# A change to a kernel

A Trainium2 kernel in raw Bass. Each change is traced through the code before it is run; then its result is given, and at the end why.

## The inputs

From the reference program:

~~~python
D_MODEL = 1024
BATCH = 1
SEQ = 512
DEPTH = 1
N_META = 16
BLOCK = 128
LEAD = BLOCK
FOX_HD = 64
FOX_HEADS = D_MODEL // FOX_HD
FOX_W = FOX_HEADS * FOX_HD
RET_HEADS = 4
RET_DK = D_MODEL // (2 * RET_HEADS)
RET_DV = 2 * RET_DK
RET_QK = RET_HEADS * RET_DK
RET_V = RET_HEADS * RET_DV
D_FF = ((8 * D_MODEL // 3 + 127) // 128) * 128
IN_SIZES = (FOX_W, FOX_W, FOX_W, FOX_HEADS, RET_QK, RET_QK, RET_V, RET_V, D_MODEL, D_MODEL)
N_IN = sum(IN_SIZES)
IN_SPLITS = [int(s) for s in np.cumsum(IN_SIZES)[:-1]]
EPS = 1e-6
GN_EPS = 1e-5
ROPE_BASE = 10000.0
FORGET_BIAS_INIT = 3.0
NEG = -1e30
_first_inputs = first_inputs
_narrow_inputs = first_inputs
CHUNK = 64
EPS_2 = 1e-5
N_BRANCH = 2
GMLP_BLOCK = 128
GMLP_WIDTH = 1024
GMLP_GROUPS = 8
GMLP_GDIM = GMLP_WIDTH // GMLP_GROUPS
SSM_INNER = 2 * D_MODEL
SSM_HEAD_DIM = 64
SSM_HEADS = SSM_INNER // SSM_HEAD_DIM
SSM_GROUPS = 4
SSM_HPG = SSM_HEADS // SSM_GROUPS
SSM_STATE = 128
SSM_CONV = 4
SSM_CHUNK = CHUNK
def setup_inputs(seed=0):
    out = dict(first_inputs(seed))
    for name, value in second_inputs(seed + 1).items():
        if name != "x":
            out[name + "_2"] = value
    for name, value in third_inputs(seed + 2).items():
        if name != "x":
            out[name + "_3"] = value
    return out
def setup_inputs(seed=0):
    import zlib
    import numpy as np
    out = dict(_drawn_inputs(seed))
    spreads = {}
    factors = {}
    for name, (base, spread) in spreads.items():
        noise = np.random.default_rng([zlib.crc32(name.encode()), seed]).standard_normal(out[name].shape)
        drawn = base * np.exp(spread * noise) if base else spread * noise
        out[name] = jnp.asarray(drawn.astype(out[name].dtype))
    for name, factor in factors.items():
        out[name] = (out[name] * factor).astype(out[name].dtype)
    return out
~~~

## The kernel

This version passes the check below. Parts that the changes do not touch are left out, as marked.

~~~python
from contextlib import ExitStack
import numpy as np
import concourse.bass as bass
from concourse import mybir
F32 = mybir.dt.float32
ALU = mybir.AluOpType
ACT = mybir.ActivationFunctionType
AX = mybir.AxisListType
P = 128
T = 512
META = 16
TM = T + META
# ... lines 13 to 55 left out
    def wait(self, n=None):
# ... lines 57 to 122 left out
class Kernel:
# ... lines 124 to 134 left out
        self.work = self.sb(ctx, "work", WORK)
        self.x_landed = [self.sems.take(16) for _ in range(KD)]
        self.gain_landed, self.tables_landed, self.constants = self.sems.take(16), self.sems.take(16 * 4), self.sems.take(1)
    def bank(self, b, width=T, rows=P, at=0):
        return self.ps[0:rows, b * T + at:b * T + at + width]
    def wide(self, b, width, rows=P):
        return self.bank(b, rows=rows) if width == T else self.ps[0:rows, b * T:(b + 2) * T].rearrange("p (h n) -> p h n", n=T)[:, :, 0:HALF]
# ... lines 142 to 145 left out
class TileNorm:
    def __init__(self, K, X, U, gain, eps, made, width=T, bank=6):
        self.K, self.X, self.U, self.gain, self.eps, self.made, self.width, self.first_bank = K, X, U, gain, eps, made, width, bank
# ... lines 149 to 172 left out
    def tile_act(self, act, c):
        act.wait_ge(*self.made(c + 1))
        act.activation(self.u(c), self.x(c), ACT.Copy, scale=self.gain(c)).then_inc(self.unscaled.h, 1)
# ... lines 176 to 194 left out
    def root_act(self, act):
        K, own = self.K, self.K.own_act.of(act)
        r = self.r() if self.width == T else split(self.r())
        act.wait_ge(*self.summed(1))
        own(act.activation(r, K.wide(self.first_bank, self.width), ACT.Ln, scale=1.0 / D, bias=K.eps[self.eps][:, :]))
        own.wait()
        act.activation(r, r, ACT.Exp, scale=-0.5).then_inc(self.rooted.h, 1)
class ScaledNorm(TileNorm):
# ... lines 203 to 209 left out
    def tile_act(self, act, c):
# ... lines 211 to 214 left out
        act.activation(self.u(c), self.x(c), ACT.Copy, scale=self.gain(c)).then_inc(self.unscaled.h, 1)
# ... lines 216 to 235 left out
class DoubleNorm(ScaledNorm):
# ... lines 237 to 241 left out
    def take_signals(self):
# ... lines 243 to 245 left out
        self.weighed, self.gained = take(1), take(1)
# ... lines 247 to 251 left out
        K = self.K
        gains = K.column["final_norm_w_2"], K.column["norm1_g_3"]
        dve.tensor_tensor(K.gains[:, :], *(K.vectors[:, at:at + KD] for at in gains), ALU.mult).then_inc(self.gained.h, 1)
    def tile_act(self, act, c):
# ... lines 256 to 262 left out
        act.activation(self.u(c), self.x(c), ACT.Copy, scale=self.K.gains[:, c:c + 1]).then_inc(self.unscaled.h, 1)
# ... lines 264 to 282 left out
    def root_act(self, act):
        K, own, r, second = self.K, self.K.own_act.of(act), self.first_r, self.second_r
        act.wait_ge(*self.summed(1))
        own(act.activation(r, K.bank(6), ACT.Ln, scale=1.0 / D, bias=K.eps[self.eps][:, :]))
# ... lines 287 to 290 left out
        act.wait_ge(*self.weighed(1))
# ... lines 292 to 294 left out
    def scale_dve(self, dve, done):
        K, own, first, second = self.K, self.K.own_dve.of(dve), self.first_r, self.second_r
        dve.wait_ge(*self.rooted(1))
        dve.wait_ge(*self.summed(2))
        dve.tensor_tensor(second, second, K.bank(7), ALU.mult).then_inc(self.weighed.h, 1)
# ... lines 300 to 306 left out
class FeedForward:
    BANK = {1: 6, 2: 0, 6: 1, 3: 2, 4: 3, 5: 4, 7: 5}
    UP_ORDER, DOWN_ORDER = (1, 2, 3, 6, 5, 7, 4), (1, 2, 6, 5, 7, 3, 4)
    def __init__(self, K, X, U, up, down, norm, width=T, conv=None, out=None):
        self.K, self.X, self.U, self.up, self.down, self.norm, self.width, self.conv, self.out = K, X, U, up, down, norm, width, conv, out
# ... lines 312 to 316 left out
        self.one, self.three, self.five, self.copied = (take(self.jobs) for _ in range(4))
# ... lines 318 to 324 left out
    def work(self, at, width=None):
# ... lines 326 to 348 left out
        K = self.K
# ... lines 350 to 366 left out
        K, own = self.K, self.K.own_pool.of(pool)
# ... lines 368 to 406 left out
        K, norm, up = self.K, self.norm, self.up
# ... lines 408 to 425 left out
        K, up = self.K, plan is self.up
# ... lines 427 to 449 left out
    def bank_free_pe(self, pe, j, m):
# ... lines 451 to 454 left out
        elif m == 1:
            pe.wait_ge(*self.copied(j))
# ... lines 457 to 510 left out
    def copy_act(self, act, j):
# ... lines 512 to 514 left out
        act.activation(self.m1(), self.banks(1, 1), ACT.Copy).then_inc(self.copied.h, 1)
# ... lines 516 to 545 left out
    def first_dve(self, dve):
        K, norm = self.K, self.norm
# ... lines 548 to 551 left out
        for i in range(2):
            raw = self.in_bank(self.work(self.c_at(0, i), self.width))
            dve.tensor_tensor(raw, K.wide(self.first_bank(i), self.width), self.in_bank(norm.r()), ALU.mult).then_inc(self.read_first.h, 1)
# ... lines 555 to 569 left out
    def three_dve(self, dve, j, at):
        dve.wait_ge(*self.copied(j + 1))
# ... lines 572 to 591 left out
        K, own = self.K, self.K.own_dve.of(dve)
# ... lines 593 to 600 left out
        before = [own(dve.tensor_scalar(acc[ct], raw[ct], weight[ct][0], vector(K, name_b)(channel[ct]), ALU.mult, ALU.add))
                  for ct in range(2)]
# ... lines 603 to 636 left out
    def put(self, width):
        at = self.top
        self.top += width
        assert self.top <= self.width, (self.top, self.width)
        return at
# ... lines 642 to 661 left out
        self.buf, self.pitch, self.start, self.stride, self.work, self.sums = buf, pitch, start, stride, work, sums
# ... lines 663 to 692 left out
class Sevens:
# ... lines 694 to 696 left out
    def __init__(self, K, plans, banks, sums_at, parts_at, made=None, after=None, by_token=()):
        self.K, self.banks, self.sums_at, self.parts_at, self.made = K, banks, sums_at, parts_at, made
        self.after, self.by_token = after, by_token
# ... lines 700 to 703 left out
        self.one, self.copied, self.three, self.read_three, self.five, self.read_five = (take(n) for _ in range(6))
# ... lines 705 to 717 left out
    def bank(self, x):
        return by(self.K.bank(self.banks[x]), self.H)
# ... lines 720 to 728 left out
        K, own = self.K, self.K.own_pool.of(pool)
# ... lines 730 to 806 left out
        K = self.K
# ... lines 808 to 829 left out
    def bank_free_pe(self, pe, j, m):
        if j == 0:
            self.after.bank_free_pe(pe, len(self.after.jobs), m)
        elif m == 1:
            pe.wait_ge(*self.copied(j))
# ... lines 835 to 845 left out
    def one_act(self, act, j):
# ... lines 847 to 851 left out
        act.activation(self.part(0), self.half_bank(1), ACT.Copy).then_inc(self.copied.h, 1)
    def three_dve(self, dve, j, c11):
        dve.wait_ge(*self.copied(j + 1))
# ... lines 855 to 861 left out
    def three_into_dve(self, dve, j, c11):
        dve.wait_ge(*self.copied(j + 1))
# ... lines 864 to 877 left out
    def held_dve(self, dve, j):
        p = self.parts_at
        dve.wait_ge(*self.copied(j + 1))
# ... lines 881 to 926 left out
class FirstMixer:
    def __init__(self, K, d, tables, X, U, plans, scratch, norm):
        self.K, self.d, self.tables, self.X, self.U, self.plans, self.scratch, self.norm = K, d, tables, X, U, plans, scratch, norm
# ... lines 930 to 936 left out
        work, at = K.work, lambda start: lambda i, p: start + i * 2 * T + p * HALF_BANK
        self.early = Sevens(K, [plans["fox_q"], plans["fox_v"]], (4, 5, 0, 1), self.early_sums_at,
                            (self.vbd, self.vbd + HALF_BANK, self.L + 2 * T, self.L + 2 * T + HALF_BANK), by_token=[plans["fox_v"]])
# ... lines 940 to 944 left out
    def places(self):
        A = self.A = Arena(self.K.work, WORK)
# ... lines 947 to 952 left out
        self.L, self.pt, self.ncb = A.put(3 * T), A.put(2 * T), A.put(2 * T)
# ... lines 954 to 965 left out
        self.kz, self.qx, self.st = self.L, self.L + T, self.L + 2 * T
        self.R, self.yn = self.pt, self.ncb
# ... lines 968 to 974 left out
        self.pts = (self.pt, self.pt + T, self.ga + 6 * T, self.ga + 7 * T)
        self.hot, self.line, self.bucket = self.L, self.pt, self.ncb
    def take_signals(self):
        K = self.K
        self.s = {name: K.sems.take(n) for name, n in dict(
# ... lines 980 to 983 left out
            scored=64, scaled=64, probs=64, turned=64, copied=64, weighed=16,
# ... lines 985 to 990 left out
        A, S, tb = self.A, self.s, self.tables
# ... lines 992 to 998 left out
        A, S, tb = self.A, self.s, self.tables
# ... lines 1000 to 1038 left out
        A, S, U = self.A, self.s, self.U
# ... lines 1040 to 1094 left out
        A, S = self.A, self.s
# ... lines 1096 to 1102 left out
        S = self.s
# ... lines 1104 to 1119 left out
        K, plan = self.K, self.plans["fox_f"]
# ... lines 1121 to 1131 left out
        K, A, S = self.K, self.A, self.s
# ... lines 1133 to 1135 left out
        pe.matmul(K.bank(2, rows=NSA_HEADS), A(self.bucket, NSA_HEADS, rows), A(self.hot + part * T, T, rows), start=True, stop=True)\
          .then_inc(S["line_made"].h, 1)
    def bias_line_dve(self, dve, part):
        K, A, S = self.K, self.A, self.s
# ... lines 1140 to 1142 left out
        K, A, S = self.K, self.A, self.s
# ... lines 1144 to 1157 left out
        K, S, U, plan = self.K, self.s, self.U, self.plans["fox_k"]
# ... lines 1159 to 1180 left out
        K, S = self.K, self.s
# ... lines 1182 to 1188 left out
        K, A, S = self.K, self.A, self.s
# ... lines 1190 to 1195 left out
        S = self.s
# ... lines 1197 to 1215 left out
        K, A, S, plan = self.K, self.A, self.s, self.plans["fox_v"]
# ... lines 1217 to 1232 left out
    def units(self):
        return [(p, h, i) for p in range(FOX_PAIRS) for i in reversed(range(NT)) for h in range(2)]
    def column(self, u):
        p, h, i = self.units()[u]
# ... lines 1237 to 1239 left out
    def attention_pe(self, pe, side):
        K, A, S = self.K, self.A, self.s
        units = self.units()
        n = len(units)
# ... lines 1244 to 1250 left out
        for s in range(n + 8):
# ... lines 1252 to 1262 left out
            if 2 <= s < n + 2:
                u = s - 2
                i = units[u][2]
                pe.wait_ge(*S["probs"](u + 1))
                if u:
                    pe.wait_ge(*S["copied"](u))
                for t in range(i + 1):
                    last = pe.transpose(K.bank(2, P, P, t * P), A(self.L + (u % 3) * T + t * P, P), K.ident[:, :])
# ... lines 1271 to 1276 left out
    def weigh_heads_pe(self, pe, first):
        A, S = self.A, self.s
        pe.wait_ge(*S["copied"](first + 4))
        pair = self.units()[first][0]
        if first % PAIR_UNITS == 0 and pair > 1:
            pe.wait_ge(*S["y_ready"](pair - 1))
        for u in (first, first + 2):
            i = self.units()[u][2]
            for t in range(i + 1):
                for h in range(2):
                    last = pe.matmul(self.pair_bank(pair)[half(h), i * P:(i + 1) * P], A(self.v + t * D + (2 * pair + h) * 64, 64),
                                     A(self.pts[(u + h) % 4] + t * P, P), start=u % PAIR_UNITS == 0 and t == 0, stop=False,
                                     skip_group_check=True)
        last.then_inc(S["weighed"].h, 1)
    def scores_pe(self, pe, s):
        K, A, S = self.K, self.A, self.s
        p, _, i = self.units()[s]
# ... lines 1294 to 1304 left out
        K, A, S = self.K, self.A, self.s
# ... lines 1306 to 1314 left out
        K, A, S = self.K, self.A, self.s
# ... lines 1316 to 1319 left out
        A, S = self.A, self.s
# ... lines 1321 to 1327 left out
        K, A, S = self.K, self.A, self.s
# ... lines 1329 to 1370 left out
        S, plan = self.s, self.plans[name]
# ... lines 1372 to 1374 left out
        before = dict(ret_q=0, ret_k=2)[name]
        return plan.done(at // 2) if at % 2 else S["side"](before + at // 2 + 1)
    def channel_tile_pe(self, pe, name, c, src, stride):
        K, S, plan = self.K, self.s, self.plans[name]
# ... lines 1379 to 1390 left out
        K, S, U = self.K, self.s, self.U
# ... lines 1392 to 1425 left out
        S = self.s
# ... lines 1427 to 1439 left out
    def retention_pe(self, pe):
        K, A, S = self.K, self.A, self.s
# ... lines 1442 to 1444 left out
        for h in range(RET_HEADS):
# ... lines 1446 to 1449 left out
            else:
                pe.wait_ge(*S["y_ready"](8))
                pe.wait_ge(*S["scaled"](64))
                pe.wait_ge(*S["copied"](64))
# ... lines 1454 to 1487 left out
        S = self.s
# ... lines 1489 to 1503 left out
    def scalar(self, act):
        K, A, S, V = self.K, self.A, self.s, self.V
# ... lines 1506 to 1523 left out
        for j in range(4):
# ... lines 1525 to 1535 left out
            if j == 0:
                act.wait_ge(*S["cm_made"](1))
                act.activation(A(self.cm, FOX_HEADS * META), K.bank(2, FOX_HEADS * META), ACT.Copy).then_inc(S["cm_copied"].h, 1)
        for pair in range(2):
            act.wait_ge(*S["vm_made"](pair + 1))
            act.activation(by(A(self.vm + pair * T, T), 256), by(K.ps[:, 2 * T:4 * T], T)[:, :, 0:256], ACT.Copy).then_inc(S["vm_read"].h, 1)
# ... lines 1542 to 1556 left out
        S, r = self.s, self.key_inverse(n)
# ... lines 1558 to 1563 left out
    def attention_act(self, act):
        K, A, S = self.K, self.A, self.s
        units = self.units()
        n = len(units)
        ends = self.ends(self.early_tiles(), SIDE, 5)
        for s in range(n + 8):
# ... lines 1570 to 1573 left out
            if 2 <= s < n + 2:
                u = s - 2
                i = units[u][2]
                act.wait_ge(*S["turned"](u + 1))
                if u > 3:
                    act.wait_ge(*S["weighed"](u // 4))
                act.activation(A(self.pts[u % 4], (i + 1) * P), K.bank(2, (i + 1) * P), ACT.Copy).then_inc(S["copied"].h, 1)
            if s < n:
                c = self.column(s)
                Ls = A(self.L + (s % 3) * T, (units[s][2] + 1) * P)
                act.wait_ge(*S["scaled"](s + 1))
                act.activation(Ls, Ls, ACT.Exp, scale=-1.0, bias=A(self.stat_min + c, 1), accum_out=A(self.stat_sum + c, 1))\
# ... lines 1586 to 1588 left out
            if s >= PAIR_UNITS:
# ... lines 1590 to 1593 left out
                if rel == 1:
                    act.wait_ge(*S["meta_turned"](p))
                    act.activation(A(self.mt + ((p - 1) % 2) * P, P), K.bank(5, P), ACT.Copy).then_inc(S["meta_copied"].h, 1)
                if rel == 3:
                    act.wait_ge(*S["spread"](p))
                    act.activation(A(self.q + (p - 1) * T, T), K.bank(5), ACT.Copy).then_inc(S["spread_copied"].h, 1)
# ... lines 1600 to 1606 left out
    def early_side_act(self, act, name, at):
        K, A = self.K, self.A
# ... lines 1609 to 1611 left out
        if name == "ret_k":
            for h in range(2):
                last = act.activation(A(self.rk + at * TM + h * HALF, HALF), K.bank(6 + h, HALF), ACT.Copy)
# ... lines 1615 to 1617 left out
        elif name == "ret_q":
            last = act.activation(A(self.rq + at * T, T), K.bank(b), ACT.Copy)
        elif at[1] == 2:
            last = act.activation(A(self.rvm + at[0] * 256, 256, slice(0, META)), K.bank(b, 256, META), ACT.Copy)
        else:
            last = act.activation(A.strided(self.rv + 2 * at[1] * D + at[0] * 256, (D, 2), (1, 256)), by(K.bank(b), 256), ACT.Copy)
        last.then_inc(*self.side_read(place))
    def retention_act(self, act):
        K, A, S, V = self.K, self.A, self.s, self.V
        ends = self.late_ends(("one", "open"))
        act.wait_ge(*S["ret_loaded"](16 * 4))
        for h in range(RET_HEADS):
# ... lines 1630 to 1632 left out
            act.activation(A(self.kz, T), K.bank(0), ACT.Copy, scale=A(self.zeta + h, 1))
            rows = slice(0, META)
            act.activation(A(self.kzm, P, rows), K.bank(2, P, META), ACT.Copy, scale=A(self.zeta + 2 * RET_HEADS + h, 1, rows))\
# ... lines 1636 to 1643 left out
        A, S, V, D = self.A, self.s, self.V, self.side
# ... lines 1645 to 1665 left out
        K, A, S, V = self.K, self.A, self.s, self.V
# ... lines 1667 to 1706 left out
        A, S = self.A, self.s
# ... lines 1708 to 1712 left out
        K, A, S = self.K, self.A, self.s
# ... lines 1714 to 1730 left out
        K, A, S = self.K, self.A, self.s
# ... lines 1732 to 1743 left out
    def attention_dve(self, dve, own):
        K, A, S = self.K, self.A, self.s
        units = self.units()
        n = len(units)
# ... lines 1748 to 1754 left out
        for s in range(n + 8):
            p, rel = s // PAIR_UNITS, s % PAIR_UNITS
            if s < n:
                _, h, i = units[s]
# ... lines 1759 to 1769 left out
                dve.tensor_tensor_reduce(out=A(self.L + (s % 3) * T, w), in0=K.bank(s % 2, w), in1=A(self.row_at(p, h), w), scale=FOX_SCALE,
# ... lines 1771 to 1784 left out
    def meta_scores_dve(self, dve, own, p):
        K, A, S = self.K, self.A, self.s
# ... lines 1787 to 1790 left out
        four = dict(h=2, m=META)
        dve.scalar_tensor_tensor(out=mm.rearrange("p (i h m) -> p i (h m)", **four), in0=K.bank(5, P).rearrange("p (i h m) -> p i (h m)", **four),
# ... lines 1793 to 1800 left out
        A, S = self.A, self.s
# ... lines 1802 to 1805 left out
        A, S = self.A, self.s
# ... lines 1807 to 1815 left out
        A, S = self.A, self.s
# ... lines 1817 to 1821 left out
        K, A, S = self.K, self.A, self.s
# ... lines 1823 to 1836 left out
        K, A, S, V = self.K, self.A, self.s, self.V
# ... lines 1838 to 1887 left out
        S, D = self.s, self.side
# ... lines 1889 to 1909 left out
        A, S, D = self.A, self.s, self.outs
# ... lines 1911 to 1940 left out
class SecondMixer:
# ... lines 1942 to 1945 left out
        self.K, self.d, self.tables, self.X, self.U, self.plans, self.line, self.norm = K, d, tables, X, U, plans, sums, norm
# ... lines 1947 to 1957 left out
        work, at = K.work, lambda start: lambda i, p: start + i * 2 * T + p * HALF_BANK
# ... lines 1959 to 1966 left out
        A = self.A = Arena(self.K.work, WORK)
# ... lines 1968 to 1988 left out
    def take_signals(self):
        K = self.K
        self.s = {name: K.sems.take(n) for name, n in dict(
            loaded=16 * 5, w_loaded=16, spatial_loaded=16 * 3, cleared=1,
            rates=1, folded=1, logs=1, acum_ready=1, ended=1, turned_times=1, by_token=1, token_exps=1, end_ready=1, line_stored=16,
            ab0=16 * 8, ab1=16 * 8, first=4, read0=3, read1=3, read2=2, begun=16, convolved=16, ready=24, grouped=4, copied=4, masked=4,
# ... lines 1995 to 1999 left out
        A, S, tb, d = self.A, self.s, self.tables, self.d
# ... lines 2001 to 2008 left out
        A, S, d = self.A, self.s, self.d
# ... lines 2010 to 2036 left out
        S = self.s
# ... lines 2038 to 2057 left out
        K, S = self.K, self.s
# ... lines 2059 to 2107 left out
        K, S = self.K, self.s
# ... lines 2109 to 2152 left out
        S = self.s
# ... lines 2154 to 2169 left out
        K, A, S = self.K, self.A, self.s
# ... lines 2171 to 2180 left out
    def group_pe(self, pe, g):
        K, A, S = self.K, self.A, self.s
# ... lines 2183 to 2186 left out
        else:
            pe.wait_ge(*S["copied"](g))
# ... lines 2189 to 2194 left out
    def turn_pe(self, pe, j):
        K, A, S = self.K, self.A, self.s
# ... lines 2197 to 2199 left out
        else:
            pe.wait_ge(*S["copied"](SSM_GROUPS))
# ... lines 2202 to 2206 left out
        K, A, S = self.K, self.A, self.s
# ... lines 2208 to 2214 left out
        K, A, S = self.K, self.A, self.s
# ... lines 2216 to 2231 left out
        K, A, S = self.K, self.A, self.s
# ... lines 2233 to 2239 left out
        K, A, S = self.K, self.A, self.s
# ... lines 2241 to 2247 left out
        K, A, S = self.K, self.A, self.s
# ... lines 2249 to 2253 left out
        A, S = self.A, self.s
# ... lines 2255 to 2304 left out
        A, S = self.A, self.s
# ... lines 2306 to 2312 left out
        A, S = self.A, self.s
# ... lines 2314 to 2323 left out
        A, S = self.A, self.s
# ... lines 2325 to 2329 left out
    def scalar(self, act):
        K, A, S, V = self.K, self.A, self.s, self.V
# ... lines 2332 to 2347 left out
        for g in range(SSM_GROUPS):
            act.wait_ge(*S["grouped"](g + 1))
            act.activation(A(self.bt + g * T, T), K.bank(self.group_banks(g)[0]), ACT.Copy).then_inc(S["copied"].h, 1)
# ... lines 2351 to 2409 left out
        A, S = self.A, self.s
# ... lines 2411 to 2419 left out
        S = self.s
# ... lines 2421 to 2437 left out
        A, S = self.A, self.s
# ... lines 2439 to 2443 left out
        A, S = self.A, self.s
# ... lines 2445 to 2459 left out
        A, S = self.A, self.s
# ... lines 2461 to 2474 left out
        A, S = self.A, self.s
# ... lines 2476 to 2485 left out
        A, S = self.A, self.s
# ... lines 2487 to 2492 left out
        K, A, S = self.K, self.A, self.s
# ... lines 2494 to 2497 left out
        own(act.activation(r, K.bank(5), ACT.Ln, scale=1.0 / (4 * P), bias=A(self.eps, 1)))
# ... lines 2499 to 2776 left out
CW = 32
BUCKETS = 32
BIAS_W = T
HEAD = 64
LINES = 16
SCALE = HEAD ** -0.5
KK = CMP_BLOCK // 2
GATE_W = 3 * NSA_HEADS
RWKV_IN = 14
RWKV_TILES = 4
CHUNK = 64
CHUNKS = T // CHUNK
BLOCKS = 2 * NT
E_HALF = float(np.exp(-0.5))
BIG = 3e38
RWKV_ORDER = (12, 13, 4, 5, 0, 1, 6, 7, 2, 3, 8, 9, 10, 11)
class ThirdMixer:
    def __init__(self, K, d, tables, X, U, plans, scratch, norm):
        self.K, self.d, self.tables, self.X, self.U, self.plans, self.scratch, self.norm = K, d, tables, X, U, plans, scratch, norm
        self.V = lambda name: vector(K, name)
        self.places()
        self.take_signals()
        self.take_scan_signals()
        norm.first_r = self.A(self.tmp, T)
    def places(self):
        A = self.A = Arena(self.K.work, WORK)
        self.mixed = A.put(KD * T)
        self.r, self.k, self.v = (A.put(4 * T) for _ in range(3))
        self.low, self.glow = A.put(T), A.put(T)
        self.bonus = A.put(4 * T)
        self.ar = A.put(8 * T)
        self.bias = A.put(7 * 2 * T)
        self.w1, self.kv2, self.win = self.bias, self.bias + 4096, self.bias + 5120
        self.ks = self.bias + NSA_HEADS * BIAS_W
        self.q = A.put(4 * T)
        self.vv = A.put(2 * T + HEAD)
        self.L, self.pt = A.put(3 * T), A.put(2 * T)
        self.lc, self.ptc = A.put(8 * CW), A.put(2 * P)
        self.kc, self.vbd = A.put(2 * CW), A.put(8 * HEAD)
        self.hid_k, self.hid_v = A.put(2 * CMP), A.put(8 * CW)
        self.w2, self.b2k, self.b2v = A.put(2 * HEAD), A.put(HEAD), A.put(HEAD)
        self.kx = A.put(3 * HEAD)
        self.gates, self.gw, self.seen = A.put(NT * GATE_W), A.put(KD * GATE_W), A.put(1)
        self.ms, self.kms, self.ngain = A.put(48), A.put(1), A.put(3)
        self.stat_min, self.stat_sum = A.put(64), A.put(64)
        self.tail, self.cmp_stat = A.put(8), A.put(24)
        self.tmp = A.put(T)
# ... lines 2824 to 2830 stand in the diff
        A.top = self.bias + (-self.bias) % P
        self.si, self.rr = A.put(8 * T), A.put(8 * T)
        self.an, self.vn = A.put(4 * T), A.put(4 * T)
        A.top = max(A.top, nsa_top)
        self.starts, self.lora, self.centre = A.put(T), A.put(T), A.put(P)
        self.masks = self.tmp
        self.ends = A.put(RWKV_TILES * CHUNKS)
        self.eps = A.put(1)
        self.st = self.mixed + 4 * T
        self.be, self.ce = (self.low, self.lora), (self.starts, self.hid_k)
        self.g2 = self.k
        self.bn, self.cn = 0, 4 * T
    def take_signals(self):
        K = self.K
        self.s = {name: K.sems.take(n) for name, n in dict(
            const_a=16 * 4, const_b=16 * 6, bias_landed=16 * P // LINES, lora_landed=16 * 2, scan_landed=16,
            cleared=1, k_cleared=1, mix_weights=1,
            kv_laid=1, kv_scaled=2, windows=4, q_done=3, q_squared=4, q_means=1, q_rooted=1, q_scaled=4, q_turned=4, q_ready=4,
            k_done=2, kv_copied=4, k_means=1, k_rooted=1, k_scaled=1, k_turned=2, k_ready=2, gates_done=1, gates_read=2,
            hidden=2, activated=2, second=1, kc_means=1, kc_rooted=1, kc_scaled=1, kc_turned=1, kc_ready=2, vbd_ready=8,
            rw_done=14, rw_stay=14, rw_ready=14,
            low_ready=2, lora_done=4, lora_read=4, kk_squared=4, kk_summed=4, kk_rooted=4, summed_w=4, ex_ready=4, exps=4,
            kk_ready=4, ma_ready=4, r_ready=4, features=4, t1_ready=4, bonus_summed=4, bonus_copied=4, bonus_ready=4,
            scored=64, scaled=64, probs=64, weighted=64, turned=64, copied=64, weighed=16, y_copied=4,
            c_scored=4, c_biased=4, c_probs=4, c_weighted=4, c_turned=4, c_copied=4, c_weighed=4, c_cleared=1).items()}
    def take_scan_signals(self):
        K = self.K
        self.z = {name: K.sems.take(n) for name, n in dict(
            g2_landed=16, be_ready=4, v_turned=4, v_copied=4, bca_turned=4, bca_copied=4, scb=4, scb_masked=4, st_masked=4, ab_copied=4, rk_masked=4, scc=4, scc_masked=4,
            inv1=4, w0=4, w0_copied=4, l1=4, l1_copied=4, l2=4, l2_copied=4, l2_grown=4, l3=4, l3_copied=4, l3_grown=4, l4=4, l4_grown=4,
            m1=4, m1_copied=4, x16=4, m2=4, m2_grown=4, m3=4, m3_copied=4, x32=4, m4=4, m4_grown=4, gu=4, gu_copied=4,
            mt_copied=4, qt=4, qt_ready=4, fed=4, chained=24, state=28, y_started=4, y_done=4, y_copied=4,
            mean=4, squared=4, var=4, inverse=4, lifted=4, logged=2, gate=4, gate_copied=4,
            scaled=4, shifted=4, out=4, out_even=4).items()}
        self.made = K.sems.take(KD)
    def early_sync(self, sp):
        A, S, d, tb = self.A, self.s, self.d, self.tables
        sp.wait_ge(*self.norm.made(KD))
        sp.dma_start(by(A(self.gw, KD * GATE_W), GATE_W),
                       d["w_in_3"][0].rearrange("(k p) n -> p k n", p=P)[:, :, 1280:1280 + GATE_W]).then_inc(S["const_a"].h, 16)
        for i in range(2):
            sp.dma_start(by(A(self.w1 + i * KK * P, KK * P), P), d["cmp_w1_3"][0][i].rearrange("(k p) m -> p k m", p=P))\
                .then_inc(S["const_a"].h, 16)
        sp.dma_start(A(self.seen, 1), tb["cmp_seen"]).then_inc(S["const_a"].h, 16)
        for at, src in ((self.w2, d["cmp_w2_3"][0][0]), (self.w2 + HEAD, d["cmp_w2_3"][0][1])):
            sp.dma_start(A(at, HEAD), src).then_inc(S["const_b"].h, 16)
        for at, i in ((self.b2k, 0), (self.b2v, 1)):
# ... lines 2878 to 3054 left out
    def second_pe(self, pe):
# ... lines 3056 to 3058 left out
        pe.matmul(K.bank(2, HEAD, 2 * CMP), A(self.hid_k, 2 * CMP), A(self.w2, HEAD), start=True, stop=True)
# ... lines 3060 to 3066 left out
            .then_inc(S["kc_turned"].h, 1)
    def lora_pe(self, pe, t):
        K, A, S = self.K, self.A, self.s
        f = self.lora + t * P
        if t == 0:
            pe.wait_ge(*S["low_ready"](1))
            pe.wait_ge(*S["lora_landed"](16 * 2))
            pe.wait_ge(*S["k_ready"](2))
        else:
            pe.wait_ge(*S["lora_read"](t))
        pe.matmul(K.bank(0), A(f, P, half(0)), A(self.low, T, half(0)), start=True, stop=True)
        pe.matmul(K.bank(1), A(f, P, half(1)), A(self.low, T, half(1)), start=True, stop=True).then_inc(S["lora_done"].h, 1)
    def kk_sum_pe(self, pe, t):
        K, S = self.K, self.s
        pe.wait_ge(*S["kk_squared"](t + 1))
        if t == 0:
            pe.wait_ge(*S["kv_copied"](2))
        else:
            pe.wait_ge(*S["kk_rooted"](t))
        pe.matmul(K.bank(7), K.head_ones[:, :], self.feature_buffers(t)["sq"], start=True, stop=True).then_inc(S["kk_summed"].h, 1)
    def bonus_pe(self, pe, t):
        K, S = self.K, self.s
        pe.wait_ge(*S["t1_ready"](t + 1))
        if t == 0:
            pe.wait_ge(*S["activated"](2))
        elif t == 1:
            pe.wait_ge(*S["kc_ready"](2))
            pe.wait_ge(*S["vbd_ready"](8))
        else:
            pe.wait_ge(*S["bonus_copied"](t - 1))
        pe.matmul(K.bank(3 - t % 2), K.head_ones[:, :], self.feature_buffers(t)["t1"], start=True, stop=True)\
            .then_inc(S["bonus_summed"].h, 1)
    HALVES = ((3, 0), (2, 1))
    TILES = (3, 0, 2, 1)
    def units(self):
        return [(i, jj, j, g, br) for tiles in self.HALVES for jj in range(2) for g in range(NSA_GROUPS) for br in range(2)
                for j in (2 * jj, 2 * jj + 1) for i in tiles]
    def y_half(self, i, g, j):
        at = self.y_bank_of(i) * T + (2 * g + j // 2) * P
        return self.K.ps[half(j % 2), at:at + P]
    def y_bank_of(self, i):
        return {3: 4, 0: 5, 2: 7, 1: 4}[i]
    def attention_pe(self, pe):
        K, A, S = self.K, self.A, self.s
        units = self.units()
        n = len(units)
        pe.wait_ge(*S["k_ready"](2))
# ... lines 3114 to 3127 stand in the diff
                pe.wait_ge(*S["weighted"](u + 1))
                if u > 1:
                    pe.wait_ge(*S["copied"](u - 1))
                for t in range(i + 1):
                    last = pe.transpose(K.bank(2 + u % 2, P, P, t * P), A(self.Ls[u % 4] + t * P, P), K.ident[:, :])
                last.then_inc(S["turned"].h, 1)
            step = s % 16
            if s < n and step in (3, 9, 13):
                self.compressed_pe(pe, s // 16, (3, 9, 13).index(step))
    def weigh_four_pe(self, pe, units, four):
        K, A, S = self.K, self.A, self.s
        pe.wait_ge(*S["copied"](4 * four + 4))
        if four == 0:
            pe.wait_ge(*S["rw_ready"](14))
        elif four == 8:
            pe.wait_ge(*S["kk_rooted"](4))
            pe.wait_ge(*S["y_copied"](1))
        for tile in range(2):
            i, _, _, g, br = units[4 * four + tile]
# ... lines 3147 to 3153 stand in the diff
        K, A, S = self.K, self.A, self.s
        i = self.TILES[x]
        if part == 0:
            pe.wait_ge(*(S["c_copied"](x) if x else S["rw_ready"](14)))
            for j in range(4):
                last = pe.matmul(K.bank(6, 2 * CW, P, j * 2 * CW), A(self.q + j * T + i * P, P), A(self.kc, 2 * CW), start=True, stop=True)
            last.then_inc(S["c_scored"].h, 1)
        elif part == 1:
            pe.wait_ge(*S["c_weighted"](x + 1))
            for g in range(NSA_GROUPS):
                last = pe.transpose(K.bank(6, P, P, (2 + g) * P), A(self.lcs[x] + g * P, P), K.ident[:, :])
            last.then_inc(S["c_turned"].h, 1)
        else:
            pe.wait_ge(*S["c_copied"](x + 1))
            for g in range(NSA_GROUPS):
                for j in range(4):
                    last = pe.matmul(self.y_half(i, g, j), A(self.vbd + g * 256 + j * HEAD, HEAD), A(self.ptc + g * P, P),
                                     start=False, stop=True, skip_group_check=True)
            last.then_inc(S["c_weighed"].h, 1)
    def scalar(self, act):
        K, A, S, V = self.K, self.A, self.s, self.V
        plan = self.plans["nsa_in"]
        self.norm.root_act(act)
        for i in range(2):
            act.wait_ge(*S["kv_scaled"](i + 1))
            for par in range(2):
                for g in range(NSA_GROUPS):
                    last = act.activation(A(self.kv2 + i * T + g * 256, 256, half(par)),
                                          A(self.kv_raw + i * T, T, half(g))[:, par:T:2], ACT.Copy)
        last.then_inc(S["kv_laid"].h, 1)
        for t in range(NT):
            act.wait_ge(*(S["q_done"](t + 1) if t < NT - 1 else plan.done(2)))
            act.activation(A(self.q_raw + t * T, T), K.bank(2 + t), ACT.Copy)
            act.activation(A(self.sq_q + t * T, T), K.bank(2 + t), ACT.Square).then_inc(S["q_squared"].h, 1)
        for br in range(2):
            for b in range(2):
                bank = by(K.bank((6 if br == 0 else 0) + b), 256)
                act.wait_ge(*(S["k_done"](br + 1) if b == 0 else plan.done(3 + br)))
                at = b * 4 * P + br * P
                act.activation(A.blocks(self.k_raw + at, 2, 2 * P, P), bank[:, :, 0:P], ACT.Copy)
                act.activation(A.blocks(self.sq_k + at, 2, 2 * P, P), bank[:, :, 0:P], ACT.Square)
                act.activation(A.blocks(self.vv + at, 2, 2 * P, P), bank[:, :, P:2 * P], ACT.Copy).then_inc(S["kv_copied"].h, 1)
        act.wait_ge(*S["q_means"](1))
        act.activation(A(self.ms, 32), A(self.ms, 32), ACT.Sqrt).then_inc(S["q_rooted"].h, 1)
        act.wait_ge(*S["k_means"](1))
        act.activation(A(self.ms + 32, 16), A(self.ms + 32, 16), ACT.Sqrt).then_inc(S["k_rooted"].h, 1)
        act.wait_ge(*S["gates_done"](1))
# ... lines 3201 to 3203 left out
        for j in range(4):
            act.wait_ge(*S["q_turned"](j + 1))
            act.activation(A(self.q + j * T, T), K.bank(j), ACT.Copy, scale=V("q_norm_g_3")(0)).then_inc(S["q_ready"].h, 1)
# ... lines 3207 to 3210 left out
        for b in range(2):
            act.wait_ge(*S["k_cleared"](1))
            act.wait_ge(*S["k_turned"](b + 1))
            for g in range(NSA_GROUPS):
                last = act.activation(A(self.ks + (2 * g + b) * T, T, half(g)), K.bank(b)[half(g)], ACT.Copy,
# ... lines 3216 to 3219 left out
        act.activation(A(self.hid_k, 2 * CMP), K.bank(3, 2 * CMP), ACT.Gelu_apprx_tanh, bias=V("cmp_b1_3")(0)).then_inc(S["activated"].h, 1)
# ... lines 3221 to 3236 left out
        for g in range(NSA_GROUPS):
            act.activation(A(self.kc + g * CW, CMP, half(g)), K.ps[half(g), 2 * T + 256 + g * CMP:2 * T + 256 + (g + 1) * CMP], ACT.Copy,
# ... lines 3239 to 3256 left out
    def rwkv_stay_act(self, act, k):
        K, A, S = self.K, self.A, self.s
        for n in (2 * k, 2 * k + 1):
            tile = RWKV_ORDER[n]
            act.wait_ge(*self.rwkv_done(n))
            act.activation(A(self.r + tile * T, T), K.bank(4 + n % 3), ACT.Copy, scale=self.V("rwkv_mix")(RWKV_IN + tile))\
                .then_inc(S["rw_stay"].h, 1)
    def lora_act(self, act, t):
        K, S, V, f = self.K, self.s, self.V, self.feature_buffers(t)
        act.wait_ge(*S["lora_done"](t + 1))
        if t == 0:
            act.wait_ge(*S["q_turned"](4))
        elif t == 1:
            act.wait_ge(*S["k_turned"](2))
        else:
            act.wait_ge(*S["features"](t - 1))
            act.wait_ge(*S["ma_ready"](t - 1))
        act.activation(f["sg"], K.bank(0), ACT.Sigmoid, bias=V("w0_3")(t))
        act.activation(f["a"], K.bank(1), ACT.Sigmoid, bias=V("a0_3")(t)).then_inc(S["lora_read"].h, 1)
    def square_kk_act(self, act, t):
        S, f = self.s, self.feature_buffers(t)
        act.wait_ge(*S["rw_ready"](RWKV_ORDER.index(4 + t) + 1))
        if t > 1:
            act.wait_ge(*S["kk_ready"](t - 1))
        act.activation(f["sq"], self.A(self.k + t * T, T), ACT.Square, scale=self.V("k_k_3")(t)).then_inc(S["kk_squared"].h, 1)
    def root_kk_act(self, act, t):
        S, f = self.s, self.feature_buffers(t)
        act.wait_ge(*S["kk_summed"](t + 1))
        act.activation(f["sq"], self.K.bank(7), ACT.Sqrt).then_inc(S["kk_rooted"].h, 1)
    def exps_act(self, act, t):
        S, f = self.s, self.feature_buffers(t)
        act.wait_ge(*S["summed_w"](t + 1))
        if t:
            act.wait_ge(*S["r_ready"](t))
            act.wait_ge(*S["features"](t))
        act.activation(f["e_pos"], f["cl"], ACT.Exp, scale=-E_HALF)
        act.wait_ge(*S["ex_ready"](t + 1))
        act.activation(f["sg"], f["sg"], ACT.Exp, scale=-E_HALF)
        act.activation(f["cl"], f["cl"], ACT.Exp, scale=E_HALF).then_inc(S["exps"].h, 1)
    def bonus_act(self, act, t):
        S = self.s
        act.wait_ge(*S["bonus_summed"](t + 1))
        act.activation(self.A(self.bonus + t * T, T), self.K.bank(3 - t % 2), ACT.Copy).then_inc(S["bonus_copied"].h, 1)
    def attention_act(self, act):
        K, A, S = self.K, self.A, self.s
        units = self.units()
        n = len(units)
        for s in range(n + 3):
            if s >= 3:
# ... lines 3306 to 3314 stand in the diff
                act.wait_ge(*S["scaled"](s + 1))
                act.activation(Ls, Ls, ACT.Exp, scale=-1.0, bias=A(self.stat_min + s, 1), accum_out=A(self.stat_sum + s, 1))\
                    .then_inc(S["probs"].h, 1)
            step, x = s % 16, s // 16
            if s < n and step == 5:
                act.wait_ge(*S["c_biased"](x + 1))
                seen = by(A(self.lcs[x], 8 * CW), CW)[:, :, 0:8 * self.TILES[x] + 7]
                act.activation(seen, seen, ACT.Exp, scale=-SCALE).then_inc(S["c_probs"].h, 1)
            if s < n and step == 10:
                act.wait_ge(*S["c_turned"](x + 1))
# ... lines 3325 to 3331 stand in the diff
            self.copy_y_act(act, x)
    def copy_y_act(self, act, x):
        K, A, S = self.K, self.A, self.s
        i = self.TILES[x]
        act.wait_ge(*S["weighed"](8 * (x // 2) + 8))
        act.wait_ge(*S["c_weighed"](x + 1))
        act.activation(A.blocks(self.mixed + i * P, NT, T, P), by(K.bank(self.y_bank_of(i)), P), ACT.Copy).then_inc(S["y_copied"].h, 1)
    def vector(self, dve):
        K, A, S, V = self.K, self.A, self.s, self.V
        own = K.own_dve.of(dve)
        plan = self.plans["nsa_in"]
        self.norm.scale_dve(dve, plan.done(0))
        for i in range(2):
            dve.tensor_tensor(A(self.kv_raw + i * T, T), K.bank(i), self.norm.r(), ALU.mult).then_inc(S["kv_scaled"].h, 1)
        c = K.column["rwkv_mix"]
        dve.tensor_scalar(K.vectors[:, c + RWKV_IN:c + 2 * RWKV_IN], K.vectors[:, c:c + RWKV_IN], -1.0, 1.0, ALU.mult, ALU.add)\
           .then_inc(S["mix_weights"].h, 1)
        own(dve.tensor_scalar(A(self.ngain, 3), cols(K.vectors, K.column["k_norm_g_3"], 3), -1.0, None, ALU.mult))
        dve.wait_ge(*S["kv_laid"](1))
        for i in range(2):
            by_stride = A(self.kv2 + i * T, T).rearrange("p (g c b) -> p b g c", g=NSA_GROUPS, b=8)
            for a in range(2):
                pos = cols(K.vectors, K.column["cmp_pos_3"] + i * KK + a * 8, 8)
                dve.tensor_tensor(A(self.win + (i * KK + a * 8) * 2 * CMP, 8 * 2 * CMP).rearrange("p (b g c) -> p b g c", b=8, g=NSA_GROUPS),
                                  by_stride[:, :, :, a:a + CMP], pos.unsqueeze(2).unsqueeze(3).to_broadcast([P, 8, NSA_GROUPS, CMP]),
                                  ALU.add).then_inc(S["windows"].h, 1)
        self.norm.settle_dve(dve)
        for t in range(NT):
            dve.wait_ge(*S["q_squared"](t + 1))
            last = dve.tensor_reduce(A(self.ms + t * 8, 8), by(A(self.sq_q + t * T, T), HEAD), AX.X, ALU.add)
        own(last)
        own.wait()
        dve.tensor_scalar(A(self.ms, 32), A(self.ms, 32), 1.0 / HEAD, 1e-6, ALU.mult, ALU.add).then_inc(S["q_means"].h, 1)
        dve.wait_ge(*S["kv_copied"](4))
        own(dve.tensor_reduce(A(self.ms + 32, 16), by(A(self.sq_k, 2 * T), HEAD), AX.X, ALU.add))
        own.wait()
        dve.tensor_scalar(A(self.ms + 32, 16), A(self.ms + 32, 16), 1.0 / HEAD, 1e-6, ALU.mult, ALU.add).then_inc(S["k_means"].h, 1)
        dve.wait_ge(*S["q_rooted"](1))
        own(dve.reciprocal(A(self.ms, 32), A(self.ms, 32)))
        own.wait()
        for t in range(NT):
            dve.tensor_tensor(A(self.sq_q + t * T, T).rearrange("p (j g n) -> p g j n", g=NSA_GROUPS, n=HEAD),
                              A(self.q_raw + t * T, T).rearrange("p (g j n) -> p g j n", g=NSA_GROUPS, n=HEAD),
                              spread(A(self.ms + t * 8, 8).rearrange("p (g j) -> p g j", g=NSA_GROUPS), HEAD), ALU.mult)\
               .then_inc(S["q_scaled"].h, 1)
        dve.wait_ge(*S["k_rooted"](1))
        own(dve.reciprocal(A(self.ms + 32, 16), A(self.ms + 32, 16)))
        own.wait()
# ... lines 3380 to 3465 left out
    def attention_dve(self, dve, own):
        K, A, S = self.K, self.A, self.s
        units = self.units()
        n = len(units)
# ... lines 3470 to 3473 left out
        for s in range(n + 1):
            if s < n:
                i, _, j, g, br = units[s]
# ... lines 3477 to 3480 left out
                dve.tensor_tensor_reduce(out=A(self.Ls[s % 4], w), in0=K.bank(s % 2, w),
                                         in1=A(self.bias + (g * 4 + j) * BIAS_W + (3 - i) * P, w), scale=SCALE, scalar=BIG,
                                         op0=ALU.add, op1=ALU.min, accum_out=A(self.stat_min + s, 1)).then_inc(S["scaled"].h, 1)
            if s:
                u = s - 1
                i, _, j, g, br = units[u]
                probs = A(self.Ls[u % 4], (i + 1) * P)
# ... lines 3488 to 3490 left out
                dve.tensor_scalar(probs, probs, A(self.tail + u % 2, 1), A(self.gates + i * GATE_W + 3 * (4 * g + j) + 1 + br, 1),
# ... lines 3492 to 3573 left out
    def scan_pe(self, pe):
# ... lines 3575 to 3587 left out
        for t in N:
            pe.wait_ge(*(S["c_copied"](4), S["scaled"](64), S["scaled"](64), S["copied"](64))[t])
# ... lines 3590 to 3727 left out
        rest = self.early_products_pe(pe)
        for n in range(1, CHUNKS - 1):
            for t in N:
# ... lines 3731 to 3735 left out
                if t % 2:
                    next(rest)
        pe.wait_ge(*Z["state"](28))
        for t in N:
# ... lines 3740 to 3747 left out
            next(rest)
# ... lines 3749 to 3758 left out
        next(rest)
# ... lines 3760 to 3763 left out
        next(rest)
        self.variance_pe(pe, 2)
        self.variance_pe(pe, 3)
        for _ in rest:
# ... lines 3768 to 3863 left out
    def scan_act(self, act):
# ... lines 3865 to 3867 left out
        def copy(dst, src, name):
            act.activation(dst, src, ACT.Copy).then_inc(Z[name].h, 1)
# ... lines 3870 to 3874 left out
        for t in N:
            b = 4 * (t % 2)
            act.wait_ge(*Z["bca_turned"](t + 1))
            act.activation(self.U[:, self.bn + t * T:self.bn + (t + 1) * T], K.bank(b), ACT.Copy)
            act.activation(self.U[:, self.cn + t * T:self.cn + (t + 1) * T], K.bank(b + 1), ACT.Copy)
# ... lines 3880 to 3887 left out
        for t in N:
# ... lines 3889 to 3891 left out
            act.activation(s_of(t), by(K.bank(b), CHUNK), ACT.Copy)
# ... lines 3893 to 3895 left out
        for t in N:
            b = first[t]
            act.wait_ge(*Z["l2_grown"](t + 1))
            act.activation(s_of(t), by(K.ps[:, b * T:(b + 2) * T], 2 * CHUNK)[:, :, 0:CHUNK], ACT.Copy)
# ... lines 3900 to 4033 left out
VECTOR_ROWS = 768
# ... lines 4035 to 4087 left out
def start_sync(sp, K, d, tables, X, up):
# ... lines 4089 to 4094 left out
    rest = slice(gains.stop, VECTOR_ROWS)
    sp.dma_start(K.vectors[:, rest], d["vectors"][:, rest]).then_inc(K.tables_landed.h, 16)
    for dst, name in ((K.ident, "ident"), (K.head_ones, "head_ones"), (K.causal, "causal")):
        sp.dma_start(dst[:, :], tables[name]).then_inc(K.tables_landed.h, 16)
def three_blocks_kernel(nc, d, tables, columns, scratch, sums, out):
    with ExitStack() as ctx:
# ... lines 4101 to 4113 left out
        ffn1.next, ffn1.follower, norm.bank_free, norm.first_free = norm, mix1, ffn1.copied(ffn1.jobs), ffn1.read_five(ffn1.jobs)
# ... lines 4115 to 4124 left out
        ffn3.next, ffn3.follower, norm.bank_free, norm.first_free = norm, mix3, ffn3.copied(ffn3.jobs), ffn3.read_three(ffn3.jobs)
# ... lines 4126 to 4252 left out
~~~

## The check

Each version is built for the chip and then run in the instruction-level simulator with its race detector on. The run must end, and the outputs must be finite and agree with the reference within bounds. A version can fail by a data race, a semaphore race, a deadlock, NaN or inf, wrong values, a read of memory that it has not written, or a refusal by the build. The simulator fills memory that was never written with NaN and refuses most reads of bytes that still belong to an earlier tile.

## Change 1, to the kernel above

~~~diff
--- before.py
+++ after.py
@@ -2824,7 +2824,8 @@
         self.q_raw, self.k_raw, self.kv_raw = self.mixed, self.mixed + 4 * T, self.r
         self.sq_q, self.sq_k = self.L, self.mixed + 6 * T
         rest = self.mixed + 4 * T
-        self.pts, self.Ls = (self.pt, self.pt + T, rest, rest + T), (self.L, self.L + T, self.L + 2 * T, rest + 2 * T)
+        wide = (A.put(T), self.hid_k)
+        self.pts, self.Ls = (self.pt, self.pt + T, rest, rest + T, *wide), (self.L, self.L + T, self.L + 2 * T, rest + 2 * T)
         self.lcs = (self.lc, rest + 3 * T, rest + 3 * T + 8 * CW, self.tmp)
         self.f = [self.mixed + i * T for i in range(4)] + [self.L + i * T for i in range(5)] + [rest + i * T for i in range(4)]
         nsa_top = A.top
@@ -3114,14 +3115,14 @@
         pe.wait_ge(*S["cleared"](1))
         pe.wait_ge(*S["kc_ready"](2))
         pe.wait_ge(*S["bonus_copied"](4))
-        for s in range(n + 4):
+        for s in range(n + 5):
             if s < n:
                 i, _, j, g, br = units[s]
                 pe.wait_ge(*(S["scaled"](s - 1) if s > 1 else S["lora_read"](4)))
                 pe.matmul(K.bank(s % 2, (i + 1) * P), A(self.q + j * T + i * P, P), A(self.ks + (2 * g + br) * T, (i + 1) * P),
                           start=True, stop=True).then_inc(S["scored"].h, 1)
-            if s >= 7 and s % 4 == 3:
-                self.weigh_four_pe(pe, units, (s - 7) // 4)
+            if s >= 8 and s % 4 == 0:
+                self.weigh_four_pe(pe, units, s // 4 - 2)
             if 3 <= s < n + 3:
                 u = s - 3
                 i = units[u][0]
@@ -3147,7 +3148,7 @@
             for t in range(i + 1):
                 for u in (4 * four + tile, 4 * four + 2 + tile):
                     last = pe.matmul(self.y_half(i, g, units[u][2]), A(self.vv + t * 2 * P + br * P + g * HEAD, HEAD),
-                                     A(self.pts[u % 4] + t * P, P), start=four % 8 == 0 and t == 0, stop=br == 1 and t == i,
+                                     A(self.pts[u % 6] + t * P, P), start=four % 8 == 0 and t == 0, stop=br == 1 and t == i,
                                      skip_group_check=True)
         last.then_inc(S["weighed"].h, 1)
     def compressed_pe(self, pe, x, part):
@@ -3306,9 +3307,9 @@
                 u = s - 3
                 i = units[u][0]
                 act.wait_ge(*S["turned"](u + 1))
-                if u > 3:
-                    act.wait_ge(*S["weighed"](u // 4))
-                act.activation(A(self.pts[u % 4], (i + 1) * P), K.bank(2 + u % 2, (i + 1) * P), ACT.Copy).then_inc(S["copied"].h, 1)
+                if u > 5:
+                    act.wait_ge(*S["weighed"]((u - 6) // 4 + 1))
+                act.activation(A(self.pts[u % 6], (i + 1) * P), K.bank(2 + u % 2, (i + 1) * P), ACT.Copy).then_inc(S["copied"].h, 1)
             if s < n:
                 i = units[s][0]
                 Ls = A(self.Ls[s % 4], (i + 1) * P)
@@ -3325,7 +3326,7 @@
                 if x:
                     act.wait_ge(*S["c_weighed"](x))
                 act.activation(A(self.ptc, 2 * P), K.bank(6, 2 * P, P, 2 * P), ACT.Copy).then_inc(S["c_copied"].h, 1)
-            if s == 37:
+            if s == 38:
                 for x in range(2):
                     self.copy_y_act(act, x)
         for x in range(2, NT):
~~~

### Trace

1. The diff, hunk by hunk.
- `places`: `A.put(T)` adds one 512-column buffer after `tmp`; `wide` pairs it with `self.hid_k`; `self.pts` grows from four to six starts. `nsa_top` moves up by T.
- `attention_pe`: the loop goes from n+4 to n+5 trips, and `weigh_four_pe` runs at s = 8, 12, ... with four = s // 4 - 2.
- `weigh_four_pe`: moving operand `self.pts[u % 6]`.
- `attention_act`: for u > 5 the wait is `weighed((u - 6) // 4 + 1)`; the copy goes to `pts[u % 6]`.
- `attention_act`: the first two y copies move from s == 37 to s == 38.

2. Loop coverage. n is 2·2·2·2·2·2 = 64. The last s is 68, so four = 68 // 4 - 2 = 15, and the first is 0 at s = 8. All sixteen fours run once. Transposes still stop at s = 66. This closes.

3. Does the new ACT wait protect each reused slot? Copy u overwrites the slot of unit u-6, which is read by four (u-6)//4. u=6 waits `weighed(1)`, u=9 waits `weighed(1)` (unit 3), u=10 waits `weighed(2)` (unit 4), u=63 waits `weighed(15)` (unit 57, four 14). On the reader side, four f waits `copied(4f+4)`, covering units 4f to 4f+3. Both directions are exact.

4. Can the later weighing deadlock? PE s=8 needs `copied(4)`, produced at ACT s=6, where u=3 has no weighing wait. ACT s=9 (u=6) needs `weighed(1)` from PE s=8. PE s=12 needs `copied(8)` from ACT s=10, whose u=7 needs `weighed(1)`. In the middle, ACT s=38 copies u=35 after `weighed(8)`, issued at PE s=36 with `copied(32)` from ACT s=34. The y copy then needs the same `weighed(8)` and `c_weighed(2)`, issued at PE s=29. PE s=40 runs four 8, needing `copied(36)` and `y_copied(1)`, both from ACT s=38. ACT s=38 needs `scaled(39)`, whose score matmul is at PE s=38. At the end PE s=68 needs `copied(64)` from ACT s=66, whose u=63 needs `weighed(15)` from PE s=64. No cycle.

5. PSUM accumulation. `start=four % 8 == 0 and t == 0` now fires at s=8 and s=40. `compressed_pe` adds with `start=False` at s = 13, 29, 45, 61. Each group's start still precedes its compressed additions: bank 4 starts at 8 and receives x=0 at 13; bank 7 starts at 40 and receives x=2 at 45. Bank 4's second start waits `y_copied(1)`. The Trainium skill says matmuls start and complete in program order, so this order holds.

6. Space and the fresh buffer. Growth is 512 fp32, 2048 bytes per partition. `WORK` is in lines left out, so the assertion in `put` cannot be evaluated. The fresh T lies below `nsa_top`, and `A.top = max(A.top, nsa_top)` keeps `starts` and later buffers above it. Each copy writes (i+1)·P columns before the weighing reads the same columns, so no unwritten read appears there.

7. What lies under `hid_k` with width T? `put` only adds widths. `kv2` with T columns splits into g=2, c=32, b=8, and `a:a + CMP` for a in 0, 1 is consistent with CMP 31, so `hid_k` is 62 columns. Then come `hid_v` 256, `w2` 128, `b2k` 64: 510 columns. A unit with i=3 writes 512, reaching two columns of `b2v`. Are those inputs still live? `attention_pe` waits `kc_ready(2)` and `bonus_copied(4)`; `bonus_pe` at t=1 waits `vbd_ready(8)`. The first write to slot 5 is u=5, behind `turned(6)`, hence behind those waits. By the signals' names, the setup use is over. `vbd`, still read by `compressed_pe`, sits before `hid_k` and is not touched.

8. Who else owns `hid_k`? A printed line answers: `self.be, self.ce = (self.low, self.lora), (self.starts, self.hid_k)`. The second `ce` buffer of the scan starts at exactly the new slot 5. In the version before the change nothing in attention touched it: `pts` used `pt`, `pt + T`, `rest`, `rest + T`, and `Ls` used `L` and `rest + 2 * T`. The other three operand buffers, `low`, `lora` and `starts`, are likewise untouched by attention. A writer of `ce` therefore needed no ordering against the weighing matmuls.

9. What ordering could protect it? Slot 5 holds units 5, 11, ..., 59. Unit 59 is read by four 14 at PE s=64, so a later writer on another engine needs `weighed(15)` or a later PE signal. The diff adds no wait on the `ce` side. Does finishing the vector attention loop suffice? DVE's u=63 needs `probs(64)`, at ACT s=63; by then ACT has copied only u=60, which waited `weighed((60 - 6) // 4 + 1)` = `weighed(14)`. That covers units up to 55, not 59. So even a DVE write straight after its own attention is not ordered behind the last read of slot 5. A writer on Pool started once its feature inputs exist would overlap whole trips and also collide with ACT's copies. The writer of `ce` and its waits are in lines left out; a wait on a scan signal that PE raises after attention would close the gap, but no such wait is printed.

10. Correction of scope for step 9: `scan_pe` reads `ce` after the weighings on its own queue, so the PE reads are not the hazard. The hazard is the write that precedes `bca_turned`, either WAW with ACT's copy into slot 5 or WAR with the weighing matmul. The Trainium skill's big-picture page says engines run in parallel and synchronise only through semaphores, so neither pair is ordered by position in the code.

11. Weighing. Slot arithmetic, loop ends, deadlock and accumulation close. The fresh T depends on an unseen `WORK`, a lesser risk. The leading fault is the second owner of `hid_k`: a scan operand buffer kept apart from attention's storage is now attention storage, with no added wait. The forecast is a data race on the `hid_k` columns between a `ce` write and the slot 5 copy or weighing, with some doubt because the `ce` writer is unseen.

Verdict before the run: it fails with a data race (chance of passing: 32 in 100).

### Result

The version failed with a data race.

~~~text
RaceCondition: Single-core race (core 0)
WRITE(work) without proper synchronization with prior op WRITE(work) which is Pool instruction #1115, but this WRITE is only synchronized with Pool instructions through #1111.
Prior Instruction I-2837 :  PL TensorTensor out=[dt.float32@work_set+31360:[[35200, 128], [1, 512]]] in=[dt.float32@work_set+6656:[[35200, 128], [1, 512]], dt.float32@work_set+34811:[[35200, 128], [1, 8], [0, 64]]] op=AluOpType.mult  update:S[stage_signal_66]++1
Current Instruction I-17796 : ACT Activation wait:S[stage_signal_53]>=23 out=[dt.float32@work_set+31360:[[35200, 128], [1, 128]]] in=[dt.float32@psum_set+1536:[[4096, 128], [1, 128]], 0, 1, 0] func=ActivationFunctionType.Copy  update:S[stage_signal_54]++1
~~~

## Trying a fix

Step 8 found it. Column 31360 is `hid_k`, hence `ce[1]`: Pool #1115 writes it from `k + T` and `ends + 8`, and ACT's 128-column copy into `pts[5]` hits it. Likely those values await the scan, so a wait on ACT's copy alone would not do, and slot 5 is given its own columns.

~~~diff
--- before.py
+++ after.py
@@ -2825,6 +2825,6 @@
         self.sq_q, self.sq_k = self.L, self.mixed + 6 * T
         rest = self.mixed + 4 * T
-        wide = (A.put(T), self.hid_k)
-        self.pts, self.Ls = (self.pt, self.pt + T, rest, rest + T, *wide), (self.L, self.L + T, self.L + 2 * T, rest + 2 * T)
+        wide = A.put(T)
+        self.pts, self.Ls = (self.pt, self.pt + T, rest, rest + T, wide), (self.L, self.L + T, self.L + 2 * T, rest + 2 * T)
         self.lcs = (self.lc, rest + 3 * T, rest + 3 * T + 8 * CW, self.tmp)
         self.f = [self.mixed + i * T for i in range(4)] + [self.L + i * T for i in range(5)] + [rest + i * T for i in range(4)]
@@ -2838,4 +2838,5 @@
         self.ends = A.put(RWKV_TILES * CHUNKS)
         self.eps = A.put(1)
+        self.pts += (A.put(2 * P),)
         self.st = self.mixed + 4 * T
         self.be, self.ce = (self.low, self.lora), (self.starts, self.hid_k)
~~~

Slot 5 holds only odd units, whose tile is 0 or 1, so 256 columns suffice. Placed after `eps`, it occupies 34836 to 35091, clear of `ce`, and moves no other buffer. The top becomes 35092, under the message's row of 35200; `WORK` is likely that number. The remaining risk is a left-out user of the last columns, or a left-out wait that relied on the earlier weighing step. A pass is likelier than not. Chance of passing: 78 in 100.

The patched version passed the check.

The run confirms that the shared columns were the fault; the patched version was not run on a chip. It cures the race by ending the sharing, adds no wait and keeps all six slots, for 256 more columns per partition, which leaves 108 of the 35200. That `ce` must last until the scan stays a guess at left-out lines, since a wait was not tried. The printed lines show no second place to mend.

## Why change 1 failed

The rule is from the big-picture page of the Trainium skill: engines run in parallel and synchronise only through semaphores. Before the change no printed attention line wrote to `hid_k`, so Pool's fill needed no order against attention; separate storage protected it. A chip would be harmed too, since either order can replace one engine's data with the other's. Even a copy ordered after Pool's write would destroy `ce` if, as is likely, the scan reads it after attention.

The trace in hindsight. Step 8 decided it. Of the pairs in steps 9 and 10, the Pool writer that would collide with ACT's copies is the one reported.

Step 7 is false in "A unit with i=3 writes 512, reaching two columns of `b2v`": slot 5 receives only odd units, whose i is 0 or 1, so at most 256 columns are written. That smaller width is what let the patched version give slot 5 its own columns within the row.

The doubt of step 6 about space is settled: the failing version was built and run, and its layout fits the row of 35200 columns.

To carry over. When a change hands an existing buffer to a new user, search for every other name whose range overlaps the columns that the new user touches, aliases set later in the layout included, and ask whether any printed wait orders their writers against the new ones, and whether their data must outlive the new use.
